# A change to a kernel

A Trainium2 kernel in Tile. Each change is traced through the code before it is run; then its result is given, and at the end why.

## The inputs

From the reference program:

~~~python
D_MODEL = 1024
BATCH = 1
SEQ = 512
DEPTH = 2
CHUNK = 64
Q_BLOCK = 128
MEM_LEN = 256
N_MIXERS = 2
ROPE_THETA = 500000.0
LN_EPS = 1e-5
DEEPNORM_ALPHA = (2.0 * DEPTH) ** 0.25
DEEPNORM_BETA = (8.0 * DEPTH) ** -0.25
DIFF_HEADS = 8
DIFF_HEAD_DIM = 64
DIFF_ROPE_DIM = DIFF_HEAD_DIM // 4
MLA_HEADS = 8
MLA_Q_RANK = 256
MLA_KV_RANK = 256
MLA_ROPE_DIM = 32
MLA_NOPE_DIM = 96
MLA_V_DIM = 128
IDX_HEADS = 16
IDX_DIM = 64
IDX_ROPE_DIM = IDX_DIM // 4
IDX_TOPK_MAX = 256
MEM_HEADS = 4
MEM_HEAD_DIM = D_MODEL // MEM_HEADS
N_GROUPS = 4
EXPERTS_PER_GROUP = 4
N_EXPERTS = N_GROUPS * EXPERTS_PER_GROUP
EXPERT_TOP_K = 2
EXPERT_FF = 512
N_DIFF_LAYERS = (DEPTH + 1) // 2
N_DSA_LAYERS = DEPTH // 2
kernel_name = "hybrid_diff_dsa_hmoe_deepnorm_encoder"
~~~

The reference program's inputs, by name, type and shape:

~~~text
x: float32 [1, 512, 1024]
mem: float32 [1, 256, 1024]
positions: int32 [1, 512]
a_w_in: float32 [1, 1024, 3072]
a_lambda: float32 [1, 4, 64]
a_subln_g: float32 [1, 128]
a_w_out: float32 [1, 1024, 1024]
b_w_in: float32 [1, 1024, 624]
b_q_norm_g: float32 [1, 256]
b_kv_norm_g: float32 [1, 256]
b_w_uq: float32 [1, 256, 1024]
b_w_qidx: float32 [1, 256, 1024]
b_w_uk: float32 [1, 8, 256, 96]
b_w_uv: float32 [1, 8, 256, 128]
b_w_out: float32 [1, 1024, 1024]
mem_w_kv: float32 [1024, 2048]
xa_w_q: float32 [2, 1024, 1024]
xa_w_out: float32 [2, 1024, 1024]
moe_w_group: float32 [2, 1024, 4]
moe_b_group: float32 [2, 4]
moe_w_expert: float32 [2, 1024, 16]
moe_b_expert: float32 [2, 16]
moe_w_gate: float32 [2, 16, 1024, 512]
moe_w_up: float32 [2, 16, 1024, 512]
moe_w_down: float32 [2, 16, 512, 1024]
ln_g: float32 [2, 3, 1024]
ln_b: float32 [2, 3, 1024]
~~~

## The kernel

This version passes the check below. Parts that the changes do not touch are left out, as marked.

~~~python
import math
import re
from contextlib import ExitStack
import numpy as np
import concourse.bass as bass
import concourse.tile as tile
from concourse import mybir
from concourse._compat import with_exitstack
from concourse.masks import make_identity
F32 = mybir.dt.float32
F32R = mybir.dt.float32r
F16 = mybir.dt.float16
BF16 = mybir.dt.bfloat16
I32 = mybir.dt.int32
AF = mybir.ActivationFunctionType
ALU = mybir.AluOpType
AX = mybir.AxisListType
ENG = mybir.EngineType
P = 128
D = 1024
KD = D // P
S = 512
NT = S // P
MEM = 256
FF = 512
NE = 16
CHUNK = 64
EPS = 1e-5
ALPHA = (2.0 * 2) ** 0.25
NEG = -1.0e30
TOPK = 128
CAP = 128
NONE = 600
BIG = 4096.0
NX = 6
S0 = 2
DBL = (5, 11)
HP = 400
FILL = [["q2"], ["v1", "q3"], ["q4"], ["v2", "q5"], ["m0", "q6"], ["v3", "q7"], ["m1", "m2"], ["m3"]]
NFIRST = 3
NSEC = 4
SCH = 1
PREST = 2
EX = 7
DSA = ("P0 P1 F0 P2 F1 q0 P3 F2 q1 F3 s0 s1 q2 s2 q3 s3 u0 u1 u2 u3 "
       "k0 k1 k2 k3 k4 k5 k6 k7 v0 v1 v2 v3 x1 a0 x2 a1 x3 a2 a3")
LNS = 768
TG = 2
TLNS = 1024
TMAN = {mybir.EngineType.DVE}
SCT = 4
WB = 6
RB = 3
MDEP = 6
TWO_PI = 2.0 * math.pi
C1 = 6.28125
C2 = float(np.float32(np.round((TWO_PI - C1) * 2.0 ** 19) / 2.0 ** 19))
C3 = float(np.float32(TWO_PI - C1 - C2))
RMAGIC = 1.5 * 2.0 ** 23
PI_IN = 3.1415925
IF_ENG = [ENG.PE, ENG.DVE, ENG.Activation, ENG.Pool, ENG.SP]
@with_exitstack
def encoder(ctx: ExitStack, tc: tile.TileContext, I, out, taps=None):
    nc = tc.nc
    taps = taps or {}
    const = ctx.enter_context(tc.tile_pool(name="const", bufs=1))
    sb = ctx.enter_context(tc.tile_pool(name="sb", bufs=2))
    ps = ctx.enter_context(tc.tile_pool(name="ps", bufs=2, space=bass.MemoryType.PSUM))
    dr = ctx.enter_context(tc.tile_pool(name="dr", bufs=1, space=bass.MemoryType.DRAM))
    def mm(name):
        return ps.tile([P, 512], F32, tag="mm", name=name, bufs=2)
    def tp(name):
        return ps.tile([P, 512], F32, tag="tp", name=name, bufs=2)
    def sc2(name):
        return ps.tile([P, 1024], F32, tag="sc", name=name, bufs=2)
    BUFS = dict(a=3, b=2, c=2, d=2, e=2, f=2, g=2)
    def t4(tag, name, shape=None, dtype=F32):
        return sb.tile(shape or [P, 1024], dtype, tag=tag, name=name, bufs=BUFS[tag])
    def t2(tag, name, shape=None, dtype=F32):
        return sb.tile(shape or [P, 512], dtype, tag=tag, name=name, bufs=BUFS[tag])
    def act8(name, shape, dtype=F32R):
        return sb.tile(shape, dtype, tag="act", name=name, bufs=8)
    def w8(name, shape, dtype=F32R):
        return sb.tile(shape, dtype, tag="W", name=name, bufs=WB)
    def r8(name, shape):
        return sb.tile(shape, F32, tag="R", name=name, bufs=RB)
    class Tall:
        def __init__(self, name, dtype=F32R):
            self.t = [act8(f"{name}{q}", [P, 4, S], dtype) for q in range(2)]
        def __call__(self, k, c=slice(0, S)):
            return self.t[k // 4][:, k % 4, c]
    def small(name, shape, dtype=F32, bufs=2):
        return sb.tile(shape, dtype, tag="_" + re.sub(r"\d+", "", name), name=name, bufs=bufs)
    def tap(name, t_ap):
        if name in taps:
            nc.sync.dma_start(taps[name], t_ap)
    ctx.enter_context(tc.manual_schedule(engines={ENG.SP, ENG.Pool}))
    ident = const.tile([P, P], F32, name="ident")
    make_identity(nc, ident)
    junk = const.tile([P, 1024], BF16, name="junk")
    iota = sb.tile([P, P], F32, tag="e", name="iotaw", bufs=BUFS["e"])
    nc.gpsimd.iota(iota, pattern=[[1, P]], base=0, channel_multiplier=0, allow_small_or_imprecise_dtypes=True)
    iota16 = const.tile([P, P], F16, name="iota16")
    nc.vector.tensor_copy(iota16, iota)
    pidx = const.tile([P, 1], F32, name="pidx")
    nc.gpsimd.iota(pidx, pattern=[[0, 1]], base=0, channel_multiplier=1, allow_small_or_imprecise_dtypes=True)
    tokm = const.tile([P, NT], F16, name="tokm")
    tokf = const.tile([P, NT], F32, name="tokf")
# ... lines 109 to 111 left out
    iotab = const.tile([P, P], F32, name="iotab")
    nc.vector.tensor_scalar(iotab, iota, BIG, None, op0=ALU.add)
    tri = const.tile([P, P], BF16, name="tri")
    nc.vector.tensor_scalar(tri, iota, pidx, None, op0=ALU.is_gt)
    iota_w = iota
    iota = const.tile([P, NE], F32, name="iota")
    nc.vector.tensor_copy(iota, iota_w[:, 0:NE])
    ones_b = const.tile([P, P], BF16, name="ones_b")
    nc.vector.memset(ones_b, 1.0)
    mrow = const.tile([1, P], BF16, name="mrow")
    nc.vector.memset(mrow[:, 0:CHUNK], NEG)
    nc.vector.memset(mrow[:, CHUNK:P], 0.0)
    mcol = const.tile([1, P], BF16, name="mcol")
    nc.vector.memset(mcol[:, 0:CHUNK], 0.0)
    nc.vector.memset(mcol[:, CHUNK:P], 1.0)
    posi = const.tile([P, NT], I32, name="posi")
    nc.gpsimd.dma_start(posi, I["positions"].rearrange("o (t p) -> p (o t)", p=P))
    CS = const.tile([P, NT, 32], F32, name="CS")
    SN = const.tile([P, NT, 32], F32, name="SN")
    CSD = const.tile([P, NT, 16], F32, name="CSD")
    SND = const.tile([P, NT, 16], F32, name="SND")
    def rope_tables():
        fr = const.tile([P, 16], F32, name="fr")
# ... lines 135 to 137 left out
        posf = const.tile([P, NT], F32, name="posf")
# ... lines 139 to 159 left out
    def rsqrt(x, n, name, mul, add):
        v = small("rsv" + name, [P, n])
        y = small("rsy" + name, [P, n])
        w = small("rsw" + name, [P, n])
        yi = small("rsi" + name, [P, n], I32)
        k = 2.0 ** 26
        nc.vector.tensor_scalar(v, x, mul * k, add * k, op0=ALU.mult, op1=ALU.add)
        nc.vector.tensor_scalar(yi, v.bitcast(I32), 1, None, op0=ALU.logical_shift_right)
        nc.vector.tensor_scalar(y.bitcast(I32), yi, -1, 0x5F3759DF - 2 ** 31, op0=ALU.mult, op1=ALU.add)
        for c in (3.0, 12.0, 768.0):
            if n == 1:
                nc.vector.scalar_tensor_tensor(w, y, v, y, op0=ALU.mult, op1=ALU.mult)
            else:
                nc.vector.tensor_tensor(w, y, y, op=ALU.mult)
                nc.vector.tensor_tensor(w, w, v, op=ALU.mult)
            nc.vector.scalar_tensor_tensor(y, w, -c, y, op0=ALU.add, op1=ALU.mult)
        return y
    def wsplit(raw, hi, lo, scale=None, chunks=1, eng=nc.vector):
        if scale is None:
            n = raw.shape[1] // chunks
            for c in (slice(j * n, j * n + n) for j in range(chunks)):
                nc.scalar.activation(hi[:, c], raw[:, c], AF.Copy)
                eng.tensor_tensor(lo[:, c], raw[:, c], hi[:, c].bitcast(F32), op=ALU.subtract)
        else:
            for k in range(raw.shape[1]):
                nc.scalar.activation(hi[:, k], raw[:, k], AF.Copy, scale=scale(k))
                nc.vector.scalar_tensor_tensor(lo[:, k], raw[:, k], scale(k), hi[:, k].bitcast(F32),
                                               op0=ALU.mult, op1=ALU.subtract)
        return hi, lo
    class Stream:
        def __init__(self):
            self.units, self.raw, self.n = [], {}, 0
        def add(self, name, src, shape=(P, 8, 256), scale=None, alloc=w8, depth=RB):
            loads = src if callable(src) else (lambda raw: [(raw, src)])
            self.units.append((name, loads, list(shape), scale, alloc, depth))
        def ahead(self, depth, q=nc.sync):
            for m in range(self.n, min(self.n + depth, len(self.units))):
                if m not in self.raw:
                    nm, loads, shape, _, alloc, _ = self.units[m]
                    self.raw[m] = r8(f"{nm}r", shape)
                    for sl, src in loads(self.raw[m]):
                        q.dma_start(sl, src)
        def get(self, name, chunks=1, eng=nc.vector):
            n = self.n
            nm, _, shape, scale, alloc, depth = self.units[n]
            assert nm == name, (nm, name)
            self.ahead(1)
            W = wsplit(self.raw[n], alloc(name + "h", shape), alloc(name + "l", shape), scale, chunks, eng)
            self.n += 1
            self.ahead(depth)
            return W
    U = Stream()
    def ts(t):
        return slice(t * P, (t + 1) * P)
    def mm3(o, terms):
        n = len(terms)
        for i, (lh, ll, rh, rl) in enumerate(terms):
            nc.tensor.matmul(o, lh, rh, start=i == 0, stop=False)
            nc.tensor.matmul(o, lh, rl, start=False, stop=False)
            nc.tensor.matmul(o, ll, rh, start=False, stop=i == n - 1)
    def split_evac(hi, lo, src):
        nc.scalar.activation(hi, src, AF.Copy)
        nc.vector.tensor_sub(lo, src, hi.bitcast(F32))
    def to_T(src, hT, t, name):
        pt = sc2(name)
        for k in range(8):
            nc.tensor.transpose(pt[:, k * P:(k + 1) * P], src[:, k * P:(k + 1) * P], ident)
        v = pt.rearrange("p (k n) -> p k n", k=8)
        c = slice(t * P, (t + 1) * P)
        for q in range(2):
            vq = v[:, 4 * q:4 * q + 4]
            if len(hT) == 2:
                split_evac(hT[0].t[q][:, :, c], hT[1].t[q][:, :, c], vq)
            elif q == 0:
                nc.scalar.activation(hT[0].t[q][:, :, c], vq, AF.Copy)
            else:
                nc.vector.tensor_copy(hT[0].t[q][:, :, c], vq)
    def rope(dst, src, cs, sn, n, half, name):
        c = cs.unsqueeze(1).to_broadcast([P, n, 2 * half])
        t1 = small("rpa", [P, n, 2 * half], bufs=1)
        t2 = small("rpb", [P, n, 2 * half], bufs=1)
        nc.vector.tensor_tensor(t1, src, c, op=ALU.mult)
        nc.vector.tensor_tensor(t2[:, :, 0:half], src[:, :, half:],
                                sn[:, 0:half].unsqueeze(1).to_broadcast([P, n, half]), op=ALU.mult)
        nc.vector.tensor_tensor(t2[:, :, half:], src[:, :, 0:half],
                                sn[:, half:].unsqueeze(1).to_broadcast([P, n, half]), op=ALU.mult)
        nc.vector.tensor_tensor(dst, t1, t2, op=ALU.add)
    gb_cache = {}
    def load_gb(i, j, q=nc.gpsimd):
        g = t4("a", f"g{i}{j}")
        q.dma_start(g, I["ln_g"][i, j].partition_broadcast(P))
        b = t4("a", f"b{i}{j}")
        q.dma_start(b, I["ln_b"][i, j].partition_broadcast(P))
        return g, b
    last_sq = [None]
    def ln_stats(hx, sums, name, eps=EPS):
        nmu = small(name + "m", [P, 1])
        if len(sums) == 2:
            nc.vector.tensor_scalar(nmu, sums[0], sums[1], -1.0 / D, op0=ALU.add, op1=ALU.mult)
        else:
            nc.vector.tensor_scalar(nmu, sums[0], -1.0 / D, None, op0=ALU.mult)
        ss = small(name + "s", [P, 1])
        last_sq[0] = nc.scalar.activation(junk, hx, AF.Square, bias=nmu, accum_out=ss)
        return nmu, rsqrt(ss, 1, name, 1.0 / D, eps)
    def ln_scale(hx, nmu, gb):
        nc.vector.scalar_tensor_tensor(hx, hx, nmu, gb[0], op0=ALU.add, op1=ALU.mult)
    def ln_shift(hx, rstd, gb, n=LNS):
        c = slice(0, n)
        last = nc.vector.scalar_tensor_tensor(hx[:, c], hx[:, c], rstd, gb[1][:, c], op0=ALU.mult, op1=ALU.add)
        if n < D:
            c = slice(n, D)
            nc.gpsimd.tensor_scalar(hx[:, c], hx[:, c], rstd, None, op0=ALU.mult)
            nc.gpsimd.tensor_tensor(hx[:, c], hx[:, c], gb[1][:, c], op=ALU.add)
        return last
    def wq4(ap, q):
        return ap[:, q * 256:(q + 1) * 256].rearrange("(k p) n -> p k n", p=P)
    def out_proj(oT, src, ij, name, after, R=None, pre=None):
        sums = [[small(f"{name}s{t}{hf}", [P, 1], bufs=2 * NT) for hf in range(2)] for t in range(NT)]
        gb = load_gb(*ij)
        hx = reload(src, f"{name}x")
        for hf in range(2):
            W = [U.get(f"{name}w{hf}{q}") for q in range(2)]
            for t in range(NT):
                o = mm(f"{name}o{hf}{t}")
                for q in range(2):
                    mm3(o[:, q * 256:(q + 1) * 256],
                        [(oT[0](k, ts(t)), oT[1](k, ts(t)),
                          W[q][0][:, k, :], W[q][1][:, k, :]) for k in range(8)])
                c = slice(hf * 512, hf * 512 + 512)
                nc.vector.scalar_tensor_tensor(hx[t][:, c], hx[t][:, c], ALPHA, o, op0=ALU.mult, op1=ALU.add,
                                               accum_out=sums[t][hf])
                if R:
                    router_part(R, t, hf, hx[t][:, c], f"{name}{t}{hf}")
                if hf == 1:
                    stats = ln_stats(hx[t], sums[t], f"{name}ln{t}")
                    if R:
                        router_logits(R, t, stats)
                    ln_scale(hx[t], stats[0], gb)
                    ln_shift(hx[t], stats[1], gb)
                    after(t, hx[t])
                    if pre:
                        pre(t)
    def reload(src, name, tags="abcd", q=nc.gpsimd, t0=0):
        hx = []
        for t, tag in enumerate(tags, t0):
            x = t4(tag, f"{name}{t}")
            q.dma_start(x, src[ts(t), :])
            hx.append(x)
        return hx
    def diff_attention(x_ap):
        w_in = I["a_w_in"][0]
        hT = (Tall("xTh"), Tall("xTl"))
        for t in range(NT):
            xt = t4("abcd"[t], f"x{t}")
            nc.sync.dma_start(xt, x_ap[t * P:(t + 1) * P, :])
            if t == 1:
                U.ahead(1)
            to_T(xt, hT, t, f"xT{t}")
        W0 = U.get("wqk0", chunks=4)
        rope_tables()
        lamt = t2("e", "lamt", [P, 4, 64])
# ... lines 321 to 327 left out
        nlam = const.tile([P, 1], F32, name="nlam")
# ... lines 329 to 331 left out
        nc.vector.tensor_scalar(gsub, gsub, 1.0 - lam0, None, op0=ALU.mult)
        oT = (Tall("oTh"), Tall("oTl"))
        qkT = {}
        vs = {}
        def qk_proj(h):
            W = U.get(f"wqk{h}") if h else W0
            qkT[h] = t4("a", f"qkT{h}", [P, 2, S])
            pqs = []
            for th in range(2):
                pq = mm(f"pq{h}{th}")
                pqs.append(pq)
                for u in range(2):
                    c = ts(2 * th + u)
                    mm3(pq[:, u * 256:(u + 1) * 256],
                        [(hT[0](k, c), hT[1](k, c), W[0][:, k, :], W[1][:, k, :]) for k in range(8)])
            for th in range(2):
                pq = pqs[th]
# ... lines 349 to 365 left out
                for j in range(4):
                    nc.tensor.transpose(pt[:, ts(j)], qf[:, ts(j)], ident)
                pv = pt.rearrange("p (t j n) -> p j t n", t=2, j=2)
                dst = qkT[h][:, :, th * 256:(th + 1) * 256].rearrange("p j (t n) -> p j t n", t=2)
                nc.any.tensor_copy(dst, pv)
        def v_proj(g):
            W = U.get(f"wv{g}")
            vs[g] = t4("b", f"V{g}", [P, NT, 256])
            for th in range(2):
                pv = mm(f"pv{g}{th}")
                for u in range(2):
                    c = ts(2 * th + u)
                    mm3(pv[:, u * 256:(u + 1) * 256],
                        [(hT[0](k, c), hT[1](k, c), W[0][:, k, :], W[1][:, k, :]) for k in range(8)])
                nc.any.tensor_copy(vs[g][:, 2 * th:2 * th + 2, :], pv.rearrange("p (u n) -> p u n", u=2))
        def attend(h):
            V = vs[h // 2][:, :, ts(h % 2)]
            Q, K = qkT[h][:, 0], qkT[h][:, 1]
# ... lines 384 to 436 left out
    mk_d = dr.tile([4, P, 2, MEM], F32, name="mk_d")
    mv_d = dr.tile([4, P, 2, MEM], F32, name="mv_d")
    memT = []
    def mem_T():
        mh = w8("memTh", [P, 8, MEM])
        ml = w8("memTl", [P, 8, MEM])
        for u in range(2):
            mt = t4("d", f"mem{u}")
            nc.sync.dma_start(mt, I["mem"][0, u * P:(u + 1) * P, :])
            pt = sc2(f"mT{u}")
            for k in range(8):
                nc.tensor.transpose(pt[:, k * P:(k + 1) * P], mt[:, k * P:(k + 1) * P], ident)
            v = pt.rearrange("p (k n) -> p k n", k=8)
            split_evac(mh[:, :, ts(u)], ml[:, :, ts(u)], v)
        memT.extend([mh, ml])
    def mem_kv(h):
# ... lines 453 to 455 left out
        W = U.get(f"mwk{h}")
# ... lines 457 to 461 left out
        st = t4("d", f"mks{h}", [P, 512])
        nc.any.tensor_copy(st, o)
        nc.gpsimd.dma_start(mk_d[h], st.rearrange("p (a n) -> p a n", a=2))
        W = U.get(f"mwv{h}")
# ... lines 466 to 470 left out
        st = t4("d", f"mvs{h}", [P, 512])
        nc.any.tensor_copy(st, o)
        nc.gpsimd.dma_start(mv_d[h], st.rearrange("p (a n) -> p a n", a=2))
    def mem_attention(i, hT):
        oT = (Tall(f"xoTh{i}"), Tall(f"xoTl{i}"))
        Qs = {}
        def q_proj(h):
            nm = f"{i}{h}"
            W = U.get(f"xwq{nm}")
            Q = Qs[h] = t4("a", f"xQ{nm}", [P, 2, S])
            o = [mm(f"xq{nm}{dt}") for dt in range(2)]
            for hf in range(2):
                c = slice(hf * 256, hf * 256 + 256)
                for dt in range(2):
                    mm3(o[dt][:, c], [(W[0][:, k, ts(dt)], W[1][:, k, ts(dt)], hT[0](k, c), hT[1](k, c))
                                      for k in range(8)])
            for dt in range(2):
                nc.any.tensor_copy(Q[:, dt, :], o[dt])
        def attend(h):
            nm = f"{i}{h}"
            Q = Qs[h]
# ... lines 492 to 530 left out
    h_d = dr.tile([S, D], F32, name="h_d")
    acc_d = dr.tile([S, D], F32, name="acc_d")
# ... lines 533 to 556 left out
        pt = tp(f"hTf{nm}")
# ... lines 558 to 571 left out
    def router_logits(R, t, stats):
        lg, rc = R["lg"][:, t, :], R["c"]
        nc.vector.scalar_tensor_tensor(lg, rc[:, 0:20], stats[0], lg, op0=ALU.mult, op1=ALU.add)
        nc.vector.tensor_tensor(lg, lg, R["lp"][:, 0:20], op=ALU.add)
        nc.vector.scalar_tensor_tensor(lg, lg, stats[1], rc[:, 20:40], op0=ALU.mult, op1=ALU.add)
    def router(i, R):
        lg = R["lg"]
        V = nc.vector
        n_ = [0]
        def T(shape, dtype=F32):
            n_[0] += 1
            if shape[1:] == [NT, NE] and dtype == F32:
                return sb.tile(shape, dtype, tag="rt", name=f"rt{i}_{n_[0]}", bufs=12)
            return sb.tile(shape, dtype, tag=f"rt{n_[0]}", name=f"rt{i}_{n_[0]}", bufs=1)
        def bc(x, n):
            return x.unsqueeze(2).to_broadcast([P, NT, n])
        def first(val, mx, n):
            m = T([P, NT, n])
            V.tensor_tensor(m, val, bc(mx, n), op=ALU.is_lt)
            V.scalar_tensor_tensor(m, m, 1000.0, iota[:, 0:n].unsqueeze(1).to_broadcast([P, NT, n]),
                                   op0=ALU.mult, op1=ALU.add)
            ix = T([P, NT])
            V.tensor_reduce(ix, m, axis=AX.X, op=ALU.min)
            oh = T([P, NT, n])
            V.tensor_tensor(oh, iota[:, 0:n].unsqueeze(1).to_broadcast([P, NT, n]), bc(ix, n), op=ALU.is_equal)
            return ix, oh
# ... lines 598 to 689 left out
        src, dst = xe, xb
# ... lines 691 to 715 left out
    def expert_units(i, e):
        def w(nm):
            a = I["moe_w_" + nm][i]
            return a[e] if isinstance(e, int) else a[bass.ds(e, 1)].rearrange("o a b -> (o a) b")
        us = []
        for q in range(2):
            for nm in ("gate", "up"):
                us.append((w(nm)[:, q * 256:(q + 1) * 256].rearrange("(k p) f -> p k f", p=P), [P, 8, 256]))
        for q in range(2):
            us.append((w("down")[q * 256:(q + 1) * 256, :].rearrange("(k p) f -> p k f", p=P), [P, 2, 1024]))
        return us
    last_ix = [None]
    def slot_tokens(pos, nm):
        o = tp(f"pi{nm}")
        for t in range(NT):
            oh = sb.tile([P, P], F16, tag="oh", name=f"oh{nm}{t}", bufs=2)
            nc.vector.tensor_scalar(oh, iota16, pos[:, t:t + 1], None, op0=ALU.is_equal)
            nc.tensor.matmul(o[:, 0:1], oh, tokm[:, t:t + 1], start=t == 0, stop=t == NT - 1)
        idx = small(f"ix{nm}", [P, 1], I32)
        last_ix[0] = nc.vector.tensor_scalar(idx, o[:, 0:1], float(NONE), None, op0=ALU.add)
        return idx
    def slots(who, cv, e, base, nm, dt=I32):
# ... lines 738 to 744 left out
        for t in range(NT):
            oh = sb.tile([P, P], F32, tag="ohf", name=f"oh{nm}{t}", bufs=2)
# ... lines 747 to 756 left out
    def gather_begin(nm):
        x = t4("a", f"xg{nm}")
        nc.gpsimd.memset(x, 0.0)
        return x
    def gather(idx, x):
        nc.gpsimd.indirect_dma_start(out=x, out_offset=None, in_=h_d[:, :],
                                     in_offset=bass.IndirectOffsetOnAxis(ap=idx[:, 0:1], axis=0),
                                     bounds_check=S - 1, oob_is_err=False)
    def gathered_T(x, nm, both=None):
        if both is None:
            xh = t4("b", f"xh{nm}", [P, 8, P], F32R)
            xl = t4("c", f"xl{nm}", [P, 8, P], F32R)
        else:
            xh, xl = both
        pt = sc2(f"xgT{nm}")
        for k in range(8):
            nc.tensor.transpose(pt[:, ts(k)], x[:, ts(k)], ident)
        split_evac(xh, xl, pt.rearrange("p (k n) -> p k n", k=8))
        return xh, xl
    def ff_half(q, xT, W, nm):
        xh, xl = xT
        pg = mm(f"pg{nm}{q}")
        pu = mm(f"pu{nm}{q}")
        for j, o in enumerate((pg, pu)):
            U = W(2 * q + j)
            mm3(o[:, 0:256], [(xh[:, k, :], xl[:, k, :], U[0][:, k, :], U[1][:, k, :]) for k in range(8)])
        hid = t2("f", f"hid{nm}{q}", [P, 256])
        with tc.high_priority(offset=HP):
            nc.scalar.activation(hid, pg[:, 0:256], AF.Silu)
            nc.vector.tensor_tensor(hid, hid, pu[:, 0:256], op=ALU.mult)
        return hid
    def hid_T(q, hid, nm):
        pt = tp(f"hT{nm}{q}")
        for f in range(2):
            nc.tensor.transpose(pt[:, ts(f)], hid[:, ts(f)], ident)
        hs = t2("e", f"hs{nm}{q}", [P, 2, 256], F32R)
        with tc.high_priority(offset=HP):
            split_evac(hs[:, 0], hs[:, 1], pt[:, 0:256])
        return hs
    def put_back(y, py, ix, sw):
        nc.scalar.activation(y[:, 0:512], py[:, 0:512], AF.Copy, scale=sw)
        nc.vector.tensor_scalar(y[:, 512:1024], py[:, 512:1024], sw, None, op0=ALU.mult)
        nc.gpsimd.indirect_dma_start(out=acc_d[:, :], out_offset=bass.IndirectOffsetOnAxis(ap=ix[:, 0:1], axis=0),
                                     in_=y, in_offset=None, bounds_check=S - 1, oob_is_err=False,
                                     compute_op=ALU.add)
    def ff_down(hT, W, ix, sw, nm):
        py = sc2(f"py{nm}")
        D_ = [W(4), W(5)]
        for n in range(2):
            c = slice(n * 512, (n + 1) * 512)
            mm3(py[:, c], [(hT[f // 2][:, 0, ts(f % 2)], hT[f // 2][:, 1, ts(f % 2)],
                            D_[f // 2][0][:, f % 2, c], D_[f // 2][1][:, f % 2, c]) for f in range(4)])
        put_back(t4("d", f"y{nm}"), py, ix, sw)
    def down_part(q, py, hs, Dq, halves=(0, 1)):
        for f in range(2):
            for n in halves:
                c = slice(n * 512, (n + 1) * 512)
                for k, (a, b) in enumerate(((0, 0), (0, 1), (1, 0))):
                    nc.tensor.matmul(py[:, c], hs[:, a, ts(f)], Dq[b][:, f, c], start=q == f == k == 0,
                                     stop=q == f == 1 and k == 2)
    PERM, XU = {}, {}
    def moe(i, R, before, after, first):
        rt = router(i, R)
        xg, xT = {}, {}
        blocks = {p: ([p, NE + DBL.index(p)] if p in DBL else [p]) for p in range(NE)}
        for v in range(2):
            xg[v] = gather_begin(f"{i}_{v}")
        posm = next(rt)
        SX = {}
        def place(v):
            p = v if v < NE else DBL[v - NE]
            SX[v] = slots(who, cv, prm[:, p:p + 1], None if v < NE else float(CAP), f"{i}_{v}")
        def fetch(p):
            for v in blocks.get(p, []):
                if v not in xg:
                    xg[v] = gather_begin(f"{i}_{v}")
                if v < S0:
                    ix = slot_tokens(posm[:, :, v], f"{i}_{v}")
                else:
                    place(v)
                    ix = SX[v][0]
                gather(ix, xg[v])
        def turn(p):
            for v in blocks.get(p, []):
                xT[v] = gathered_T(xg.pop(v), f"{i}_{v}")
        def block(j):
# ... lines 843 to 846 left out
            gathered_T(XG, nm, XT)
            ev = nc.values_load(xtra["ei"][0:1, j:j + 1], engines=[ENG.SP], min_val=0, max_val=NE - 1)
            us = expert_units(i, ev)
            unit = {}
            def W(q):
                if q not in unit:
                    src, shape = us[q]
                    view = [t.rearrange("p (a b) -> p a b", a=shape[1]) for t in [XR[q % 2]] + X[q % 3]]
                    nc.sync.dma_start(view[0], src)
                    wsplit(*view)
                    unit[q] = view[1:]
                return unit[q]
# ... lines 859 to 861 left out
        def extra(j):
            with tc.If(nx > j):
                block(j)
                if j + 1 < NX:
                    extra(j + 1)
        def last_select():
            sel = t2("g", f"bsel{i}", [P, S], F32R)
            ix = small(f"lx{i}", [P, 1])
            nc.vector.tensor_copy(ix, SX[NE - 1][0])
            for t in range(NT):
                nc.vector.tensor_scalar(sel[:, ts(t)], iota16, float(t * P), ix, op0=ALU.add, op1=ALU.is_equal)
            return sel, SX[NE - 1][2]
        fetch(0)
        ix0 = last_ix[0].ins
        with tc.issue_after(ix0):
            for j in range(len(first), NSEC):
                first.append(U.get(f"mw{i}_0_{j}", SCH))
            fetch(1)
        turn(0)
        for p in range(NE):
# ... lines 882 to 884 left out
            def W(j):
                if j not in unit:
                    if p == 0 and j < len(first):
                        unit[j] = first[j]
                    elif p < S0:
                        with tc.issue_after(ix0):
                            unit[j] = U.get(f"mw{i}_{p}_{j}")
                    else:
                        unit[j] = U.get(f"mw{i}_{p}_{j}")
                return unit[j]
            h = [ff_half(0, xT[v], W, n) for v, n in zip(bl, nm)]
# ... lines 896 to 905 left out
            if len(bl) == 1:
                h1 = ff_half(1, xT.pop(p), W, nm[0])
                hT = [hid_T(0, h[0], nm[0])]
                turn(p + 1)
                hT.append(hid_T(1, h1, nm[0]))
                if p + 1 < NE:
                    ff_down(hT, W, *SX[p][:2], nm[0])
            else:
                h1, hT = [], []
                for k, v in enumerate(bl):
                    hT.append(hid_T(0, h[k], nm[k]))
                    h1.append(ff_half(1, xT.pop(v), W, nm[k]))
                    if k == 0:
                        turn(p + 1)
                py = [sc2(f"py{n}") for n in nm]
                for k in range(2):
                    down_part(0, py[k], hT[k], W(4))
                    hT[k] = hid_T(1, h1[k], nm[k])
                for k, v in enumerate(bl):
                    down_part(1, py[k], hT[k], W(5))
                    put_back(t4("d", f"y{nm[k]}"), py[k], *SX[v][:2])
            if p == EX:
                XR = [act8(f"XR{i}{q}", [P, 2048], F32) for q in range(2)]
                X = [[(act8, w8)[k](f"X{i}{q}{k}", [P, 2048]) for k in range(2)] for q in range(3)]
                XG = gather_begin(f"{i}_x")
                XT = (t4("b", f"Xh{i}", [P, 8, P], F32R), t4("c", f"Xl{i}", [P, 8, P], F32R))
                nx = nc.values_load(xtra["n"][0:1, 0:1], engines=IF_ENG, min_val=0, max_val=NX)
                extra(0)
        nm = nm[0]
        W(4), W(5)
        hx = reload(acc_d, f"mhx{i}", "aaab")
        gb = (t4("c", f"mg{i}"), t4("b", f"mb{i}"))
        nc.sync.dma_start(gb[0], I["ln_g"][i, 2].partition_broadcast(P))
        if i == 0:
            U.ahead(RB)
        nc.sync.dma_start(gb[1], I["ln_b"][i, 2].partition_broadcast(P))
        py = sc2(f"py{nm}")
        yh, yl = (t4("d", f"by{v}{i}", [P, D], F32R) for v in "hl")
        down_part(0, py, hT[0], W(4))
        for n in range(2):
            c = slice(n * 512, (n + 1) * 512)
            down_part(1, py, hT[1], W(5), (n,))
            with tc.high_priority(offset=HP):
                split_evac(yh[:, c], yl[:, c], py[:, c])
        before()
        sums, nmu, ss = (small(f"m{v}{i}", [P, NT]) for v in "snq")
        def add(t):
            pc = sc2(f"pc{nm}{t}")
            for n in range(2):
                c = slice(n * 512, (n + 1) * 512)
                nc.tensor.matmul(pc[:, c], sel[:, ts(t)], yh[:, c], start=True, stop=False)
                nc.tensor.matmul(pc[:, c], sel[:, ts(t)], yl[:, c], start=False, stop=True)
            nc.vector.scalar_tensor_tensor(hx[t], pc, wsel[:, t, 1:2], hx[t], op0=ALU.mult, op1=ALU.add,
                                           accum_out=sums[:, t:t + 1])
            nc.vector.tensor_scalar(nmu[:, t:t + 1], sums[:, t:t + 1], -1.0 / D, None, op0=ALU.mult)
            nc.scalar.activation(junk, hx[t], AF.Square, bias=nmu[:, t:t + 1], accum_out=ss[:, t:t + 1])
        with tc.manual_schedule(engines=TMAN):
            done = []
            for g in range(0, NT, TG):
                for t in range(g, g + TG):
                    add(t)
                for f in done:
                    f()
                for t in range(g, g + TG):
                    ln_scale(hx[t], nmu[:, t:t + 1], gb)
                rstd = rsqrt(ss[:, g:g + TG], TG, f"mln{i}{g}", 1.0 / D, EPS / ALPHA ** 2)
                for t in range(g, g + TG):
                    ln_shift(hx[t], rstd[:, t - g:t - g + 1], gb, TLNS)
                done = [lambda t=t: after(t, hx[t]) for t in range(g, g + TG)]
            for f in done:
                f()
    def dsa(hT, W3):
        Wq, Wkv, Wr = W3
        cT = [act8(f"cT{x}", [P, 4, S]) for x in "hl"]
        krT = t2("f", "krT", [64, S], F32R)
        kiT = [t2("g", "kiTa", [P, S]), t2("f", "kiTb", [P, S])]
        for u in range(2):
            nc.gpsimd.memset(kiT[u][64 * (1 - u):64 * (1 - u) + 64, :], 0.0)
        widx = const.tile([P, NT, 16], F32, name="widx")
        pbs = {}
        def compress_mm(t):
            c = ts(t)
            pb = pbs[t] = sc2(f"bp{t}")
            p1, p2 = pb[:, 0:512], pb[:, 512:624]
            for j, W in enumerate((Wq, Wkv)):
                mm3(p1[:, j * 256:(j + 1) * 256],
                    [(hT[0](k, c), hT[1](k, c), W[0][:, k, :], W[1][:, k, :]) for k in range(8)])
            mm3(p2, [(hT[0](k, c), hT[1](k, c), Wr[0][:, k, :], Wr[1][:, k, :]) for k in range(8)])
        def compress(t):
            c = ts(t)
            pb = pbs.pop(t)
            p1, p2 = pb[:, 0:512], pb[:, 512:624]
            ss = small(f"bss{t}", [P, 2])
            for j in range(2):
                nc.scalar.activation(junk[:, 0:256], p1[:, j * 256:(j + 1) * 256], AF.Square, accum_out=ss[:, j:j + 1])
            rstd = rsqrt(ss, 2, f"brs{t}", 1.0 / 256, EPS)
            cn = t2("e", f"bcn{t}", [P, 512])
            for j in range(2):
                nc.scalar.activation(cn[:, j * 256:(j + 1) * 256], p1[:, j * 256:(j + 1) * 256], AF.Copy,
                                     scale=rstd[:, j:j + 1])
            nc.scalar.activation(widx[:, t, :], p2[:, 96:112], AF.Copy, scale=1.0 / 32)
            kk = small(f"bkk{t}", [P, 192], bufs=1)
            rope(kk[:, 0:32].unsqueeze(1), p2[:, 0:32].unsqueeze(1), CS[:, t], SN[:, t], 1, 16, f"brk{t}")
            nc.scalar.activation(kk[:, 80:128], p2[:, 48:96], AF.Copy)
            rope(kk[:, 64:80].unsqueeze(1), p2[:, 32:48].unsqueeze(1), CSD[:, t], SND[:, t], 1, 8, f"bri{t}")
            nc.vector.tensor_copy(kk[:, 32:64], kk[:, 0:32])
            nc.vector.tensor_copy(kk[:, 128:192], kk[:, 64:128])
            pk = tp(f"bkT{t}")
            nc.tensor.transpose(pk[0:64, 0:P], kk[:, 0:64], ident)
            nc.tensor.transpose(pk[:, P:2 * P], kk[:, 64:192], ident)
            nc.scalar.activation(krT[:, c], pk[0:64, 0:P], AF.Copy)
            nc.vector.tensor_sub(krT[32:64, c], pk[32:64, 0:P], krT[32:64, c].bitcast(F32))
            nc.scalar.activation(kiT[0][0:64, c], pk[0:64, P:2 * P], AF.Copy)
            nc.scalar.activation(kiT[1][64:128, c], pk[64:128, P:2 * P], AF.Copy)
            pt = tp(f"bcT{t}")
            for j in range(4):
                nc.tensor.transpose(pt[:, ts(j)], cn[:, ts(j)], ident)
            split_evac(cT[0][:, :, c], cT[1][:, :, c], pt.rearrange("p (j n) -> p j n", j=4))
        def qproj(W, t, n, half, cs, sn, dst, name):
            c = ts(t)
            pq = sc2(f"{name}p{t}")
            for hf in range(2):
                hs = slice(hf * 512, hf * 512 + 512)
                mm3(pq[:, hs], [(cT[0][:, k, c], cT[1][:, k, c], W[0][:, k, hs], W[1][:, k, hs])
                                for k in range(2)])
            d = D // n
# ... lines 1032 to 1036 left out
            for u in range(2):
                pt = mm(f"{name}T{t}{u}")
                for j in range(4):
                    nc.tensor.transpose(pt[:, ts(j)], qf[:, ts(4 * u + j)], ident)
                v = pt.rearrange("p (k n) -> p k n", k=4)
                if u:
                    nc.vector.tensor_copy(dst.t[u][:, :, c], v)
                else:
                    nc.scalar.activation(dst.t[u][:, :, c], v, AF.Copy)
        qiT = Tall("qiT", F32)
        qT = Tall("bqT", F32)
        W2 = {}
        def qi(t):
            if "qi" not in W2:
                W2["qi"] = U.get("bwqi")
            qproj(W2["qi"], t, 16, 8, CSD, SND, qiT, "qi")
        def uq(t):
            if "uq" not in W2:
                W2["uq"] = U.get("bwuq")
            qproj(W2["uq"], t, 8, 16, CS, SN, qT, "uq")
        mk3 = t2("g", "mask3", [P, 4 * P])
        mk = t4("d", "mask", [P, 6 * P])
        masks = {}
        def scores(t):
            n = (t + 1) * P
            m = mk3 if t == 3 else mk[:, t * (t + 1) // 2 * P:(t + 1) * (t + 2) // 2 * P]
            masks[t] = m
            if t == 0:
# ... lines 1065 to 1067 left out
            for pr in range(8):
                pl = sc2(f"il{t}{pr}").rearrange("p (c n) -> p c n", c=2)
                r_ = t4("a", f"ir{t}{pr}", [P, 2, 512])
                for u in range(2):
                    nc.tensor.matmul(pl[:, u, 0:n], qiT(pr, ts(t)), kiT[u][:, 0:n])
                nc.scalar.activation(r_[:, :, 0:n], pl[:, :, 0:n], AF.Relu)
                for u in range(2):
                    w = widx[:, t, 2 * pr + u:2 * pr + u + 1]
                    if pr == 0 and u == 0:
                        nc.vector.tensor_scalar(m, r_[:, u, 0:n], w, None, op0=ALU.mult)
                    else:
                        nc.vector.scalar_tensor_tensor(m, r_[:, u, 0:n], w, m, op0=ALU.mult, op1=ALU.add)
            nc.vector.memset(m[0:CHUNK, n - CHUNK:n], 2.0e8 * NEG)
        kT = Tall("bkT", F32)
        emb = t2("e", "emb", [64, P], F32R)
        nc.vector.tensor_copy(emb[0:32, :], ident[0:32, :])
        nc.vector.tensor_copy(emb[32:64, 0:32], ident[32:64, 32:64])
        nc.vector.tensor_copy(emb[32:64, 32:], ident[32:64, 0:32].unsqueeze(1).to_broadcast([32, 3, 32]))
        def uk(h):
            if "uk" not in W2:
                W2["uk"] = U.get("bwuk")
            Wuk = W2["uk"]
            o = mm(f"bk{h}")
            nc.tensor.matmul(o, emb, krT, start=True, stop=False)
            for k in range(2):
                for a, b in ((0, 0), (0, 1), (1, 0)):
                    nc.tensor.matmul(o, Wuk[a][:, k, h, :], cT[b][:, 2 + k, :], start=False,
                                     stop=k == 1 and a == 1)
            nc.scalar.activation(kT(h), o, AF.Copy)
        V = []
        def uv(t):
            if "uv" not in W2:
                W2["uv"] = U.get("bwuv")
                V.extend(w8(f"bV{q}", [P, 2, D], F32) for q in range(2))
            Wuv = W2["uv"]
            c = ts(t)
            pv = sc2(f"bv{t}")
            for hf in range(2):
                hs = slice(hf * 512, hf * 512 + 512)
                mm3(pv[:, hs], [(cT[0][:, 2 + k, c], cT[1][:, 2 + k, c],
                                 Wuv[0][:, k, 4 * hf:4 * hf + 4, :], Wuv[1][:, k, 4 * hf:4 * hf + 4, :])
                                for k in range(2)])
# ... lines 1110 to 1112 left out
        def topk(t):
            m = masks[t]
            for r in range(TOPK // 8):
                m8 = small(f"m8{t}{r}", [P, 8], bufs=4)
                nc.vector.max(m8, m)
                nc.vector.match_replace(out=m, in_to_replace=m8, in_values=m, imm_value=3.0e8 * NEG)
            nc.vector.tensor_scalar(m, m, 3.0e8 * NEG, NEG, op0=ALU.not_equal, op1=ALU.mult)
        oT = []
        sc_ = float((32 + 96) ** -0.5)
        def attend(t):
# ... lines 1123 to 1125 left out
            for g in range(2):
                po = mm(f"bpo{t}{g}")
                rs = small(f"brs_{t}{g}", [P, 4])
                for pr in range(2):
                    nm = f"{t}{g}{pr}"
                    s_ = sc2(f"bs{nm}").rearrange("p (c n) -> p c n", c=2)
                    p_ = t4("b", f"bp{nm}", [P, 2, 512])
                    mx = small(f"bmx{nm}", [P, 2], bufs=4)
# ... lines 1134 to 1139 left out
                                                       scalar=3.0e8 * NEG, op0=ALU.add, op1=ALU.max,
                                                       accum_out=mx[:, u:u + 1])
                    nc.vector.tensor_scalar(mx, mx, -sc_, None, op0=ALU.mult)
                    for u in range(2):
                        nc.scalar.activation(p_[:, u, 0:n], p_[:, u, 0:n], AF.Exp, bias=mx[:, u:u + 1], scale=sc_,
                                             accum_out=sm[:, u:u + 1])
                    for u in range(2):
                        j = 2 * pr + u
                        pt = tp(f"bpT{nm}{u}")
                        for kt in range(t + 1):
                            nc.tensor.transpose(pt[:, ts(kt)], p_[:, u, ts(kt)], ident)
                        pT = t2("f", f"bpTs{nm}{u}")
                        nc.any.tensor_copy(pT[:, 0:n], pt[:, 0:n])
                        for kt in range(t + 1):
                            nc.tensor.matmul(po[:, ts(j)], pT[:, ts(kt)], V[kt // 2][:, kt % 2, ts(4 * g + j)],
                                             start=kt == 0, stop=kt == t)
                nc.vector.reciprocal(rs, rs)
                nc.vector.tensor_tensor(ot[:, g * 512:(g + 1) * 512].rearrange("p (j d) -> p j d", j=4),
                                        po.rearrange("p (j d) -> p j d", j=4),
                                        rs.unsqueeze(2).to_broadcast([P, 4, P]), op=ALU.mult)
            if not oT:
                oT.extend([Tall("boTh"), Tall("boTl")])
            to_T(ot, oT, t, f"boT{t}")
        steps = dict(P=compress_mm, F=compress, q=qi, u=uq, s=scores, k=uk, v=uv, x=topk, a=attend)
        for st in DSA.split():
            steps[st[0]](int(st[1:]))
        return tuple(oT)
    gsub = const.tile([P, 1], F32, name="gsub")
    gq = const.tile([P, 2], F32, name="gq")
    gkv = const.tile([P, 2], F32, name="gkv")
    def plan():
        def k256(ap, c):
            return ap[:, c:c + 256].rearrange("(k p) n -> p k n", p=P)
        def k2(ap):
            return ap.rearrange("(k p) n -> p k n", p=P)
        w_in = I["a_w_in"][0]
        def qk(h):
            def loads(raw):
                return [(raw[:, :, ts(j)],
                         w_in[:, j * D + h * P:j * D + (h + 1) * P].rearrange("(k p) n -> p k n", p=P))
                        for j in range(2)]
            U.add(f"wqk{h}", loads)
        def v(g):
            U.add(f"wv{g}", k256(w_in, 2 * D + g * 256))
        def m(h):
            U.add(f"mwk{h}", k256(I["mem_w_kv"], h * 256))
            U.add(f"mwv{h}", k256(I["mem_w_kv"], D + h * 256))
        for f in ["q0", "v0", "q1"] + sum(FILL, []):
            dict(q=qk, v=v, m=m)[f[0]](int(f[1]))
        def proj(name, ap, scale=None):
            for hf in range(2):
                for q in range(2):
                    U.add(f"{name}w{hf}{q}", k256(ap, hf * 512 + q * 256), scale=scale)
        def bq(k):
            return gq[:, k:k + 1]
        def bkv(k):
            return gkv[:, k:k + 1]
        def heads(ap, w):
            def loads(raw):
                if w < P:
                    nc.gpsimd.memset(raw[:, :, :, 0:P - w], 0.0)
                return [(raw[:, k, :, P - w:], ap[:, ts(k), :].rearrange("h p n -> p h n")) for k in range(2)]
            return loads
        for i in range(2):
            if i == 0:
                proj("op0", I["a_w_out"][0], lambda k: gsub)
            else:
                w_b = I["b_w_in"][0]
                U.add("bwq", k256(w_b, 0))
                U.add("bwkv", k256(w_b, 256))
                U.add("bwr", w_b[:, 512:624].rearrange("(k p) n -> p k n", p=P), (P, 8, 112),
                      alloc=lambda name, shape: t4("d", name, shape, F32R))
                U.add("bwqi", k2(I["b_w_qidx"][0]), (P, 2, D), bq)
                U.add("bwuq", k2(I["b_w_uq"][0]), (P, 2, D), bq)
# ... lines 1214 to 1219 left out
            for n in range(6 * NE):
                p, j = divmod(n, 6)
                def loads(raw, i=i, p=p, j=j):
                    if (i, p) not in XU:
                        e = p
                        if p >= S0:
                            e = nc.values_load(PERM[i][0:1, p:p + 1], engines=[ENG.SP], min_val=0, max_val=NE - 1)
                        XU[i, p] = expert_units(i, e)
                    return [(raw, XU[i, p][j][0])]
                U.add(f"mw{i}_{p}_{j}", loads, (P, 8, 256) if j < 4 else (P, 2, 1024),
                      alloc=(act8, w8)[n % 7 % 2], depth=min(RB, (6 * S0 if n < 6 else 6 * NE) - n - 1))
    plan()
    nc.gpsimd.dma_start(gsub, I["a_subln_g"].rearrange("o d -> d o"))
# ... lines 1233 to 1235 left out
    h2_d = dr.tile([S, D], F32, name="h2_d")
    oT = diff_attention(x_ap)
    nl = 2
    for i in range(nl):
        hT = (Tall(f"hTh{i}"), Tall(f"hTl{i}"))
        def after0(t, h):
            tap(f"ln{i}0_{t}", h)
            nc.gpsimd.dma_start(h_d[ts(t), :], h)
            to_T(h, hT, t, f"hT{i}{t}")
        if i == 0:
            out_proj(oT, x_ap, (i, 0), f"op{i}", after0)
        else:
            out_proj(oT, h2_d, (i, 0), f"op{i}", after0)
        oT = mem_attention(i, hT)
        R = router_begin(i)
        def after1(t, h):
            tap(f"ln{i}1_{t}", h)
            nc.gpsimd.dma_start(h_d[ts(t), :], h)
            nc.sync.dma_start(acc_d[ts(t), :], h)
        first = []
        def pre(t):
            if t < NFIRST:
                first.append(U.get(f"mw{i}_0_{t}"))
        out_proj(oT, h_d, (i, 1), f"xp{i}", after1, R, pre)
        gT, W3 = [], []
        def before():
            if i + 1 < nl:
                gT.extend([Tall("gTh"), Tall("gTl")])
                W3.extend(U.get(n, SCT) for n in ("bwq", "bwkv"))
        def after2(t, h):
            tap(f"ln{i}2_{t}", h)
            if i + 1 == nl:
                nc.sync.dma_start(out[0, ts(t), :], h)
            else:
                nc.sync.dma_start(h2_d[ts(t), :], h)
                to_T(h, gT, t, f"gT{i}{t}")
        moe(i, R, before, after2, first)
        if i + 1 < nl:
            W3.append(U.get("bwr"))
            oT = dsa(gT, W3)
_INS = ["x", "mem", "positions", "a_w_in", "a_lambda", "a_subln_g", "a_w_out",
        "b_w_in", "b_q_norm_g", "b_kv_norm_g", "b_w_uq", "b_w_qidx", "b_w_uk", "b_w_uv", "b_w_out",
        "mem_w_kv", "xa_w_q", "xa_w_out",
        "moe_w_group", "moe_b_group", "moe_w_expert", "moe_b_expert", "moe_w_gate", "moe_w_up", "moe_w_down",
        "ln_g", "ln_b"]
_OUTS = [((1, 512, 1024), "float32")]
def kernel(**inputs):
    import concourse.bacc as _bacc
    from concourse.bass_utils import run_bass_kernel_spmd as _run
    nc = _bacc.Bacc("TRN2", target_bir_lowering=False, num_devices=1)
    arrays, aps = {}, {}
    for name in _INS:
        a = np.ascontiguousarray(inputs[name])
        arrays[f"in_{name}_dram"] = a
        aps[name] = nc.dram_tensor(f"in_{name}_dram", a.shape, mybir.dt.from_np(a.dtype), kind="ExternalInput").ap()
    outs = [nc.dram_tensor(f"out_{i}_dram", shape, mybir.dt.from_np(np.dtype(d)), kind="ExternalOutput").ap()
            for i, (shape, d) in enumerate(_OUTS)]
    with tile.TileContext(nc, schedule_with_timeline_sim=True) as tc:
        encoder(tc, aps, outs[0])
    r = _run(nc, [arrays], core_ids=[0])
    return r.results[0]["out_0_dram"]
~~~

## The check

Each version is built for the chip and then run in the instruction-level simulator with its race detector on. The run must end, and the outputs must be finite and agree with the reference within bounds. A version can fail by a data race, a semaphore race, a deadlock, NaN or inf, wrong values, a read of memory that it has not written, or a refusal by the build. The simulator fills memory that was never written with NaN and refuses most reads of bytes that still belong to an earlier tile. Tile gives a tile its slot at its first write; tiles of one tag take their slots in the order in which the code first writes them, while other ready work may be reordered; a deadlock over slots is found when the kernel is built.

## Change 1, to the kernel above

~~~diff
--- before.py
+++ after.py
@@ -42,7 +42,8 @@
 SCH = 1
 PREST = 2
 EX = 7
-DSA = ("P0 P1 F0 P2 F1 q0 P3 F2 q1 F3 s0 s1 q2 s2 q3 s3 u0 u1 u2 u3 "
+DSA0 = ("P0", "P1", "F0 P2", "F1 P3")
+DSA = ("F2 q0 F3 q1 s0 s1 q2 s2 q3 s3 u0 u1 u2 u3 "
        "k0 k1 k2 k3 k4 k5 k6 k7 v0 v1 v2 v3 x1 a0 x2 a1 x3 a2 a3")
 LNS = 768
 TG = 2
@@ -220,14 +221,17 @@
     def split_evac(hi, lo, src):
         nc.scalar.activation(hi, src, AF.Copy)
         nc.vector.tensor_sub(lo, src, hi.bitcast(F32))
-    def to_T(src, hT, t, name):
-        pt = sc2(name)
+    def to_T(src, hT, t, name, halves=False):
+        if halves:
+            pts = [mm(f"{name}{q}") for q in range(2)]
+        else:
+            pt = sc2(name)
+            pts = [pt[:, 0:512], pt[:, 512:1024]]
         for k in range(8):
-            nc.tensor.transpose(pt[:, k * P:(k + 1) * P], src[:, k * P:(k + 1) * P], ident)
-        v = pt.rearrange("p (k n) -> p k n", k=8)
+            nc.tensor.transpose(pts[k // 4][:, ts(k % 4)], src[:, ts(k)], ident)
         c = slice(t * P, (t + 1) * P)
         for q in range(2):
-            vq = v[:, 4 * q:4 * q + 4]
+            vq = pts[q].rearrange("p (k n) -> p k n", k=4)
             if len(hT) == 2:
                 split_evac(hT[0].t[q][:, :, c], hT[1].t[q][:, :, c], vq)
             elif q == 0:
@@ -959,23 +963,21 @@
                                            accum_out=sums[:, t:t + 1])
             nc.vector.tensor_scalar(nmu[:, t:t + 1], sums[:, t:t + 1], -1.0 / D, None, op0=ALU.mult)
             nc.scalar.activation(junk, hx[t], AF.Square, bias=nmu[:, t:t + 1], accum_out=ss[:, t:t + 1])
-        with tc.manual_schedule(engines=TMAN):
-            done = []
-            for g in range(0, NT, TG):
+        for g in range(0, NT, TG):
+            with tc.manual_schedule(engines=TMAN):
                 for t in range(g, g + TG):
                     add(t)
-                for f in done:
-                    f()
+                if g:
+                    for t in range(g - TG, g):
+                        after(t, hx[t])
                 for t in range(g, g + TG):
                     ln_scale(hx[t], nmu[:, t:t + 1], gb)
                 rstd = rsqrt(ss[:, g:g + TG], TG, f"mln{i}{g}", 1.0 / D, EPS / ALPHA ** 2)
                 for t in range(g, g + TG):
                     ln_shift(hx[t], rstd[:, t - g:t - g + 1], gb, TLNS)
-                done = [lambda t=t: after(t, hx[t]) for t in range(g, g + TG)]
-            for f in done:
-                f()
+        for t in range(NT - TG, NT):
+            after(t, hx[t])
     def dsa(hT, W3):
-        Wq, Wkv, Wr = W3
         cT = [act8(f"cT{x}", [P, 4, S]) for x in "hl"]
         krT = t2("f", "krT", [64, S], F32R)
         kiT = [t2("g", "kiTa", [P, S]), t2("f", "kiTb", [P, S])]
@@ -987,10 +989,10 @@
             c = ts(t)
             pb = pbs[t] = sc2(f"bp{t}")
             p1, p2 = pb[:, 0:512], pb[:, 512:624]
-            for j, W in enumerate((Wq, Wkv)):
+            for j, W in enumerate(W3[0:2]):
                 mm3(p1[:, j * 256:(j + 1) * 256],
                     [(hT[0](k, c), hT[1](k, c), W[0][:, k, :], W[1][:, k, :]) for k in range(8)])
-            mm3(p2, [(hT[0](k, c), hT[1](k, c), Wr[0][:, k, :], Wr[1][:, k, :]) for k in range(8)])
+            mm3(p2, [(hT[0](k, c), hT[1](k, c), W3[2][0][:, k, :], W3[2][1][:, k, :]) for k in range(8)])
         def compress(t):
             c = ts(t)
             pb = pbs.pop(t)
@@ -1161,9 +1163,10 @@
                 oT.extend([Tall("boTh"), Tall("boTl")])
             to_T(ot, oT, t, f"boT{t}")
         steps = dict(P=compress_mm, F=compress, q=qi, u=uq, s=scores, k=uk, v=uv, x=topk, a=attend)
-        for st in DSA.split():
-            steps[st[0]](int(st[1:]))
-        return tuple(oT)
+        def run(order):
+            for st in order.split():
+                steps[st[0]](int(st[1:]))
+        return run, oT
     gsub = const.tile([P, 1], F32, name="gsub")
     gq = const.tile([P, 2], F32, name="gq")
     gkv = const.tile([P, 2], F32, name="gkv")
@@ -1257,22 +1260,26 @@
             if t < NFIRST:
                 first.append(U.get(f"mw{i}_0_{t}"))
         out_proj(oT, h_d, (i, 1), f"xp{i}", after1, R, pre)
-        gT, W3 = [], []
+        gT, W3, D3 = [], [], []
         def before():
             if i + 1 < nl:
                 gT.extend([Tall("gTh"), Tall("gTl")])
                 W3.extend(U.get(n, SCT) for n in ("bwq", "bwkv"))
+                D3.extend(dsa(gT, W3))
         def after2(t, h):
             tap(f"ln{i}2_{t}", h)
             if i + 1 == nl:
                 nc.sync.dma_start(out[0, ts(t), :], h)
             else:
                 nc.sync.dma_start(h2_d[ts(t), :], h)
-                to_T(h, gT, t, f"gT{i}{t}")
+                to_T(h, gT, t, f"gT{i}{t}", True)
+                if t == 0:
+                    W3.append(U.get("bwr", SCT))
+                D3[0](DSA0[t])
         moe(i, R, before, after2, first)
         if i + 1 < nl:
-            W3.append(U.get("bwr"))
-            oT = dsa(gT, W3)
+            D3[0](DSA)
+            oT = tuple(D3[1])
 _INS = ["x", "mem", "positions", "a_w_in", "a_lambda", "a_subln_g", "a_w_out",
         "b_w_in", "b_q_norm_g", "b_kv_norm_g", "b_w_uq", "b_w_qidx", "b_w_uk", "b_w_uv", "b_w_out",
         "mem_w_kv", "xa_w_q", "xa_w_out",
~~~

### Trace

1. The hunks in order.
   - `DSA` loses P0..P3, F0 and F1. `DSA0` holds four strings, indexed by token tile.
   - `to_T` gains `halves`: two `mm` tiles of one bank each instead of one `sc` tile of two.
   - The `moe` tail splits its manual DVE region into one per group. `after(0)`, `after(1)` stay in the second; `after(2)`, `after(3)` move outside.
   - `dsa` reads `W3` late and returns `run, oT`.
   - `before` now calls `dsa`, which touches tags e, f, g early.
   - `after2` calls `to_T(..., True)`, takes "bwr" at t == 0 (tag d) and runs `DSA0[t]`.

2. Do the strings cover the old list? The old one starts P0 P1 F0 P2 F1 q0 P3 F2 q1 F3. The new sequence is P0, P1, F0 P2, F1 P3, then F2 q0 F3 q1. Each P and F occurs once, every P(t) precedes F(t), and `pbs.pop(t)` finds its key. From s0 on the text is identical.

3. Are Python names bound in time? `gT.extend` precedes `D3.extend(dsa(gT, W3))`, so `hT[0]` is a Tall. `D3` becomes [run, oT]. `W3[2]` is read inside `compress_mm`, first at P0, and `W3.append(U.get("bwr", SCT))` stands just before `D3[0](DSA0[t])` when t == 0. At i == 1 `before` does nothing and `after2` takes the output branch, so the empty `D3` is not indexed. `tuple(D3[1])` is taken after `attend` has extended the same list. Names close.

4. Stream order: the planned units are bwq, bwkv, bwr, bwqi, bwuq. The gets are bwq, bwkv in `before`, bwr in `after2(0)`, bwqi at q0, so the assertion in `get` holds. With SCT = 4, the raw shape [P, 8, 112] gives n = 2; chunks 0:2, 2:4, 4:6, 6:8 cover all eight k.

5. `to_T` indices: for k = 0, 3, 4, 7 the destination is `pts[0]` columns 0:128, 384:512, then `pts[1]` columns 0:128, 384:512. `rearrange(k=4)` gives [P, 4, 128], matching `hT[0].t[q][:, :, c]`. On the other path `pts` are the two 512-column halves of one `sc` tile, so the old callers read the same bytes. Each fp32 half is 2048 bytes, one bank; ACT and DVE may read it, and the Trainium skill's PSUM page asks only that different engines not meet in one bank × quadrant, which Tile orders. Legal.

6. Can the `sc` slots (two) deadlock? First writes run py, pc0..pc3, bp0, bp1, bp2, bp3, then q0. bp0 and bp1 stay live until F0 and F1. While both are held, `to_T` for t = 2 and 3 must run; with halves it takes `mm`, not `sc`. In `after2(2)`: to_T(2), F0 releases bp0, P2 takes it. In `after2(3)`: to_T(3), F1 releases bp1, P3 takes it. Then F2 frees a slot for q0's `pq`, and F3 frees one for q1. A `sc` tile in to_T(2) would have closed a cycle if F0 had to follow it; the `True` argument removes that risk.

7. `mm` (two): to_T(0) fills both, `split_evac` frees both, to_T(1) follows, and so on. compress uses `tp`: pk and pt, two tiles, evacuated within each F. No holder waits on a later user.

8. The manual DVE order at g = 2: add(2), add(3), subtracts of to_T(0), four bwr subtracts, subtracts of to_T(1), ln_scale(2), (3), rsqrt, ln_shift(2), (3). Does any early item need a late one? to_T(0) needs ln_shift(0), issued in the g = 0 region. bwr needs its raw tile, already requested by `U.ahead(RB)` before `gb[1]`, and two d slots.

9. Tag d (two): yh and yl hold both until the matmuls of add(3). bwrh and bwrl come next, and add(3) stands before `after(0)` both in the code and in the DVE order. Its `pc` matmuls depend on nothing in `after`. bwr then keeps both until P3; `mask` follows at s0, after P3. Closed.

10. Tag act (eight): gTh, gTl take 4, cT takes 2 at F0, qiT takes 2 at q0: 8. qT is first written at u0, after P3 has released the four gT tiles. The last expert's act weights end with `down_part(1, ...)`. Tag W (six): bwq and bwkv take 4, bwqi 2 at q0; bwuq at u0 comes after P3. Both fit.

11. Tags e, f, g at `before`. e: the two hs tiles end with the last down_part; `emb` takes one, cn rotates through the other. g: sel holds one, kiTa's memset takes the other; mask3 is first written at s3, after add(3) has released sel. f: kiTb and krT, after hid is consumed. The lines around `last_select` are left out, so other printed-out users of g cannot be named; among the printed lines two fit. The Pool memsets wait only on earlier work.

12. R (three): bwr's `ahead` asks for bwqi, bwuq and the next unit, whose DMA waits for bwr's split. On SP that DMA sits between the h2_d stores of t = 0 and t = 1. bwr's split needs neither store, so the queue moves on; a Pool memset into that raw tile, if any, waits for the same split.

13. Data before reads: P0 reads gT columns 0:128 just written by to_T(0), P2 reads 256:384 after to_T(2). F0 writes cT, krT, kiT columns 0:128 only; scores(t) runs after F3. kiT's zero halves and `emb` are written in `before`. `junk` is shared by the Squares on one engine and tracked. hx[0], hx[1] are read by `after` before reuse, and nothing modifies them after ln_shift. The values are those of the old order.

14. Forecast: no fault follows from the printed lines. The riskiest new access is the transposition of tiles 2 and 3 while bp0 and bp1 hold both `sc` slots; `pts = [mm(f"{name}{q}") for q in range(2)]` closes it. The remainder of doubt lies in the omitted slot users and in scheduling across the manual region's edge.

Verdict before the run: it passes the check (chance of passing: 82 in 100).

### Result

The version passed the check.

## Why change 1 passed

A near version deadlocked:

~~~text
DeadlockException: Deadlock detected!
Tile qip0_11524 (needed by I-11525, InstMatmult from kernel.py::218) is waiting for a slot of tag 'sc' of pool 'ps' (bufs=2); all of that tag's slots are held by bp2_11301, bp3_11442.
Tile bwuvh_12155 (needed by I-12157, InstActivation from kernel.py::186) is waiting for a slot of tag 'W' of pool 'sb' (bufs=6); all of that tag's slots are held by bwqih_11515, bwqil_11516, bwukh_12075, bwukl_12076, bwuqh_11935, bwuql_11936.
Tile op1w10r_12161 (needed by I-12162, InstDMACopy from kernel.py::202) is waiting for a slot of tag 'R' of pool 'sb' (bufs=3); all of that tag's slots are held by bwuvr_11521, op1w00r_11941, op1w01r_12081.
[cut]
~~~

From that version to this one:

~~~diff
--- before.py
+++ after.py
@@ -44,5 +44,5 @@
 EX = 7
 DSA0 = ("P0", "P1", "F0 P2", "F1 P3")
-DSA = ("q0 F2 q1 F3 s0 s1 q2 s2 q3 s3 u0 u1 u2 u3 "
+DSA = ("F2 q0 F3 q1 s0 s1 q2 s2 q3 s3 u0 u1 u2 u3 "
        "k0 k1 k2 k3 k4 k5 k6 k7 v0 v1 v2 v3 x1 a0 x2 a1 x3 a2 a3")
 LNS = 768
~~~

The place most easily broken is the first write of q0's `pq = sc2(f"{name}p{t}")`. Tag `sc` has two slots, and after `DSA0[3] = "F1 P3"` bp2 and bp3 hold both. The line that keeps it right is `DSA = ("F2 q0 F3 q1 ...`. F2 reads bp2 for the last time before q0 asks for a slot, and F3 does the same for bp3 before q1.

The near version wrote `q0 F2 q1 F3`. Its message fits: `qip0_11524` waits for `sc`, held by `bp2_11301, bp3_11442`. F2 needs no `sc` slot, so something else, probably another tag, kept F2 behind q0. Likely this is `small("rpa", ..., bufs=1)` or `rpb`: F2's `rope` reads bp2, but q0's rope would come first in that tag. q0's rope call is in left-out lines, so this link is unproved. The W and R waits in the message look like consequences.

The rule is the one the check states about Tile: tiles of one tag get slots in the order of their first writes. The message supplies the holders. In the original kernel the order `F0 P2 F1 q0 P3` left only bp2 held at q0.

On a chip. No chip run of this version is shown, and a pass in the simulator leaves that open.

The trace in hindsight. Step 6 decided it: "F2 frees a slot for q0's `pq`" is the link the near version lacked.

Step 14 is false in "tiles 2 and 3 while bp0 and bp1 hold both": at to_T(3) the holders are bp1 and bp2, since F0 has released bp0. Step 6 makes the same slip in "While both are held, `to_T` for t = 2 and 3 must run": in code order that holds for t = 2 only. Step 12 is false in "asks for bwqi, bwuq and the next unit": after the get of bwkv, bwr, bwqi and bwuq are already requested, so the get of bwr adds one unit.

Step 6's claim that an `sc` tile in to_T(2) "would have closed a cycle" is not run. Step 11 rested on left-out lines. The pass settles the build's slot doubts over d, act, W, e, f and g.

To carry over. When an order list of steps sharing a two-slot PSUM tag is rearranged, list the live holders at each first write and check that the step releasing one stands earlier in the list, also through single-slot tags both steps share.
